# A change to a kernel

A Trainium2 kernel in raw Bass. Each change is traced through the code before it is run; then its result is given, and at the end why.

## The inputs

From the reference program:

~~~python
D_MODEL = 1024
BATCH = 1
SEQ = 1024
DEPTH = 1
N_META = 16
CHUNK = 128
HGRN_HEADS = 4
HGRN_HEAD_DIM = 128
HGRN_WIDTH = HGRN_HEADS * HGRN_HEAD_DIM
CONV_GROUPS = 4
CONV_WIDTH_CH = 512
CONV_K = 3
MIX_WIDTH = HGRN_WIDTH + CONV_WIDTH_CH
IN_PROJ_WIDTH = 4 * HGRN_WIDTH + 3 * CONV_WIDTH_CH
N_EXPERTS = 64
TOP_K = 8
EXPERT_FF = 256
SHARED_FF = 256
ROUTED_SCALE = 2.5
EXPERT_BLOCK = 128
EPS = 1e-6
kernel_name = 'hymba_hgrn2_shortconv_moe'
_drawn_inputs = setup_inputs
def setup_inputs(seed: int = 0) -> dict:
    key = jax.random.key(seed)
    ks = jax.random.split(key, 20)
    nrm = jax.random.normal
    return {
        'x': nrm(ks[0], (BATCH, SEQ, D_MODEL), jnp.float32),
        'meta_tokens': nrm(ks[1], (N_META, D_MODEL), jnp.float32),
        'norm_mix_g': 1.0 + 0.02 * nrm(ks[2], (DEPTH, D_MODEL), jnp.float32),
        'w_in': nrm(ks[3], (DEPTH, D_MODEL, IN_PROJ_WIDTH), jnp.float32) * D_MODEL ** -0.5,
        'lb_table': 0.5 * nrm(ks[4], (DEPTH + 1, HGRN_WIDTH), jnp.float32),
        'hgrn_norm_g': 1.0 + 0.02 * nrm(ks[5], (DEPTH, HGRN_WIDTH), jnp.float32),
        'conv_w': nrm(ks[6], (DEPTH, CONV_K, CONV_WIDTH_CH), jnp.float32) * CONV_K ** -0.5,
        'conv_norm_g': 1.0 + 0.02 * nrm(ks[7], (DEPTH, CONV_WIDTH_CH), jnp.float32),
        'w_out': nrm(ks[8], (DEPTH, MIX_WIDTH, D_MODEL), jnp.float32) * MIX_WIDTH ** -0.5,
        'norm_ffn_g': 1.0 + 0.02 * nrm(ks[9], (DEPTH, D_MODEL), jnp.float32),
        'w_router': nrm(ks[10], (DEPTH, D_MODEL, N_EXPERTS), jnp.float32) * D_MODEL ** -0.5,
        'router_bias': 0.01 * nrm(ks[11], (DEPTH, N_EXPERTS), jnp.float32),
        'w_gate_e': nrm(ks[12], (DEPTH, N_EXPERTS, D_MODEL, EXPERT_FF), jnp.float32) * D_MODEL ** -0.5,
        'w_up_e': nrm(ks[13], (DEPTH, N_EXPERTS, D_MODEL, EXPERT_FF), jnp.float32) * D_MODEL ** -0.5,
        'w_down_e': nrm(ks[14], (DEPTH, N_EXPERTS, EXPERT_FF, D_MODEL), jnp.float32) * EXPERT_FF ** -0.5,
        'w_gate_s': nrm(ks[15], (DEPTH, D_MODEL, SHARED_FF), jnp.float32) * D_MODEL ** -0.5,
        'w_up_s': nrm(ks[16], (DEPTH, D_MODEL, SHARED_FF), jnp.float32) * D_MODEL ** -0.5,
        'w_down_s': nrm(ks[17], (DEPTH, SHARED_FF, D_MODEL), jnp.float32) * SHARED_FF ** -0.5,
        'norm_final_g': 1.0 + 0.02 * nrm(ks[18], (D_MODEL,), jnp.float32),
    }
def setup_inputs(seed=0):
    import zlib
    import numpy as np
    out = dict(_drawn_inputs(seed))
    spreads = {}
    factors = {}
    for name, (base, spread) in spreads.items():
        noise = np.random.default_rng([zlib.crc32(name.encode()), seed]).standard_normal(out[name].shape)
        drawn = base * np.exp(spread * noise) if base else spread * noise
        out[name] = __import__('jax').numpy.asarray(drawn.astype(out[name].dtype))
    for name, factor in factors.items():
        out[name] = (out[name] * factor).astype(out[name].dtype)
    return out
~~~

## The kernel

This version passes the check below. Parts that the changes do not touch are left out, as marked.

~~~python
import itertools
import concourse.bass as bass
from concourse import mybir
from contextlib import ExitStack
F32 = mybir.dt.float32
F32R = mybir.dt.float32r
I32 = mybir.dt.int32
ALU = mybir.AluOpType
ACT = mybir.ActivationFunctionType
P = 128
D = 1024
KT = D // P
T = 1024
TT = T // P
META = 16
ALL = META + T
# ... lines 17 to 23 left out
CAP = 160
CAP1 = CAP - P
QUARTERS = P // CAP1
DQ = D // QUARTERS
ITEMS = E_N + (T * TOPK) // CAP + 3
RUNS = CAP // CAP1
MORE = -(-T // CAP) - 1
# ... lines 31 to 37 left out
        self.engine, self.sem, self.base, self.k = engine, sem, 0, 0
# ... lines 39 to 50 left out
def shared(nc, tensors):
    with ExitStack() as ctx:
        return [ctx.enter_context(nc.sbuf_tensor(name, shape, F32R)) for name, shape in tensors]
def setup(nc, ctx, ins, K):
    def sb(name, shape, dt=F32):
        return ctx.enter_context(nc.sbuf_tensor(name, shape, dt))
    K.ident = sb("ident", [P, P])
    K.ones = sb("ones", [P, P])
    K.tab = sb("tables", [P, max((3 + RUNS) * ITEMS, 2 * HW)])
    K.idx = K.tab[:, 0:ITEMS].bitcast(I32)
    K.gate = [K.tab[:, (1 + k) * ITEMS:(2 + k) * ITEMS] for k in range(2)]
    K.quart = K.tab[:, 3 * ITEMS:(3 + RUNS) * ITEMS].bitcast(I32)
    K.expert = sb("expert", [1, ITEMS], I32)
    K.pairs = sb("pairs", [1, 1], I32)
    K.eps = sb("eps", [P, 1])
# ... lines 66 to 77 stand in the diff
    x = ins["x"].rearrange("b (j p) n -> p (b j) n", p=P)
    def keep(name, shape, dt=F32):
        return ctx_out.enter_context(nc.sbuf_tensor(name, shape, dt))
    (WI0,) = shared(nc, (("wi_high", [P, KT, HW]),))
    K.G = keep("G", [P, HEADS, T])
    (WI1,) = shared(nc, (("wi_low", [P, KT, HW]),))
    K.QO = keep("QO", [P, HEADS, T])
    K.V = K.place[:, 0:HEADS * ALL].rearrange("p (c t) -> p c t", t=ALL)
    K.ng = keep("ng", [P, 2, HEADS])
    with ExitStack() as ctx:
        def sb(name, shape, dt=F32):
            return ctx.enter_context(nc.sbuf_tensor(name, shape, dt))
        def ps(name, shape):
            return ctx.enter_context(nc.psum_tensor(name, shape, F32))
        sem = lambda n: ctx.enter_context(nc.semaphore(n))
# ... lines 93 to 96 left out
        xt = K.place[:, 0:(TT + 1) * D].rearrange("p (j n) -> p j n", n=D)
        junk = K.place[:, (TT + 1) * D:(TT + 2) * D]
        xs = [K.place[:, (TT + 2 + i) * D:(TT + 3 + i) * D] for i in range(2)]
        (XP,) = shared(nc, (("xn_parts", [P, 2, D]),))
        XN = sb("xn", [P, 2, D])
# ... lines 102 to 110 left out
        (WLO,) = shared(nc, (("w_low", [P, 2, D]),))
        WB = sb("wbuf", [P, 2, D])
        wbuf = [chunk(WB[:, i, :]) for i in range(2)]
        WS = [[chunk(m[:, k, :]) for k in two] for two, m in (((2, 3), K.WF), ((0, 1), K.WQ))]
        WC = [[chunk(m[:, k, :]) for k in range(2)] for m in (K.WF, WLO)]
        raws = [K.place[:, (2 + i) * D:(3 + i) * D] for i in range(2)]
# ... lines 117 to 136 left out
        DD, WW = ([spare[:, 2 * D + HW * (2 * k + i):2 * D + HW * (2 * k + i + 1)].rearrange("p (h t) -> p h t", h=HEADS)
# ... lines 138 to 163 left out
        blank, fill = xs[0], xs[1][:, 0:2 * CAP].rearrange("p (c w) -> p c w", w=2)
        tbl_rows = tbl_d.rearrange("(i c) w -> i (c w)", c=CAP)
# ... lines 166 to 170 left out
        block = ctx.enter_context(nc.Block())
# ... lines 172 to 191 left out
        def _(sp):
# ... lines 193 to 217 left out
            for a in range(T, T + CAP, P):
                n = min(P, T + CAP - a)
                sp.dma_start(xn2_d[a:a + n, :], blank[0:n, :]).then_inc(s_blanks, 16)
                sp.dma_start(acc_d[a:a + n, :], blank[0:n, :]).then_inc(s_blanks, 16)
            with sp.Fori(1, L1) as i:
                for s, col in ((0, COL_F), (1, COL_Q)):
                    sp.wait_ge(s_wsl, i * 2 + (NI + s - 1))
                    sp.sem_inc(s_t, 1)
                    sp.dma_start(wbuf[s], w_in[:, :, bass.ds(i * P + col, P)]).then_inc(s_w[s], 16)
        @block.gpsimd
        def _(pool):
# ... lines 229 to 235 left out
            def load_late(h, k):
                col = (COL_CV, COL_CV + HW, COL_GB + HW, COL_GB)[k]
                pool.dma_start(raws[k % 2].rearrange("p (t n) -> p t n", t=KT), w_in[:, :, bass.ds(h * P + col, P)]).then_inc(s_pw[k % 2], 16)
            for k in range(2):
                load_late(0, k)
            def store_late(h, k):
                pool.wait_ge(s_pl, h * 4 + (k + 1))
                pool.sem_inc(s_t, 1)
                pool.dma_start(parts_d[:, bass.ds(h * 4 + k, 1), :, :], duo[k % 2].rearrange("p (o k) n -> p o k n", o=1)) \
# ... lines 245 to 247 left out
            pool.iota(fill[:, :, 0], [[1, CAP]], base=T, channel_multiplier=0, allow_small_or_imprecise_dtypes=True).then_inc(s_blank, 1)
# ... lines 249 to 310 left out
        def _(pe):
# ... lines 312 to 315 left out
            def turned(c):
                n = rows_of(c)
                pe.wait_ge(s_xs, c + 1)
                if c >= 2:
                    pe.wait_ge(s_ev, c - 1)
                rows = xs[c % 2][0:n, :].rearrange("p (k t) -> p t k", t=KT)
                for t in range(KT):
                    last = pe.transpose(pt[2 * (c % 2) + t // 4][:, t % 4, 0:n], rows[:, t, :], K.ident[0:n, 0:n])
                last.then_inc(s_tr, 1)
            def values(j):
# ... lines 326 to 328 left out
                for t in range(KT):
# ... lines 330 to 336 left out
                    if j == 0 and t == KT // 2 - 1:
                        turned(1)
# ... lines 339 to 345 left out
            turned(0)
            for j in range(TT):
                values(j)
                if j + 2 <= TT:
                    turned(j + 2)
# ... lines 351 to 450 left out
        def _(act):
            def root(c):
# ... lines 453 to 459 left out
                act.activation(junk[0:n, :], xt[0:n, j, :], ACT.Square,
                               accum_out=ss[0:n, j:j + 1]).then_inc(s_ss, 1)
                act.wait_ge(s_ss, c + 1)
                act.activation(rstd[0:n, j:j + 1], ss[0:n, j:j + 1], ACT.Sqrt, bias=K.eps[0:n, 0:1], scale=1.0 / D).then_inc(s_rt, 1)
# ... lines 464 to 539 left out
            def group(h, r, g):
                if r == 0:
                    out = C[:, BLOCKS[g]] if g < 3 else K.V[:, bass.ds(h, 1), BLOCKS[g - 3]]
                    return out, part_bank(g % 3)
                tokens = slice(512 * (g % 2), 512 * (g % 2) + 512)
                return B[:, tokens] if g < 2 else K.G[:, bass.ds(h, 1), tokens], bank[g % 2][:, :]
            def store_f(i, base):
                act.wait_ge(s_mm, base + 1)
                act.sem_inc(s_t, 1)
                last = act.copy(FM[:, bass.ds(i, 1), :], bankm[:, 0:META])
                for b in range(3):
# ... lines 551 to 555 left out
                    if n:
                        last = act.copy(FP[:, first:first + n, bass.ds(i, 1), :], src.rearrange("p (c o t) -> p c o t", c=n, o=1))
                    last.then_inc(s_out, 1)
            def store_q(i, base, b):
                store(base, 4 + b, K.QO[:, bass.ds(i, 1), 512 * b:512 * b + 512], bank[b][:, :])
# ... lines 561 to 593 left out
            def turn(h, r, ahead):
# ... lines 595 to 603 left out
                act.copy(VC[:, :, :].rearrange("p h v -> p (h v)"), VT[:, bass.ds(i, 1), :])
# ... lines 605 to 630 left out
                if ahead:
                    act.wait_ge(s_ww, (i + 1) * len(LEVELS))
                    act.sem_inc(s_t, 1)
                    act.copy(QS[:, :, :], K.QO[:, :, bass.ds(i * P + P, P)]).then_inc(s_cp, 1)
                act.wait_ge(s_o, i + 1)
                act.sem_inc(s_t, 1)
                act.copy(K.QO[:, :, bass.ds(i * P, P)], o_ps[:, :, :]).then_inc(s_oev, 1)
# ... lines 638 to 643 left out
        def _(dve):
# ... lines 645 to 736 left out
            dve.wait_ge(s_blanks, 16 * (-(-TABLE_ROWS // P) + 2 * -(-CAP // P)))
# ... lines 738 to 760 left out
            def turn(i, ahead):
# ... lines 762 to 795 left out
                for l in range(1, NL):
# ... lines 797 to 807 left out
                    if ahead and l == 1:
                        clamp(P, FP[:, bass.ds(i + 1, 1), :, :].rearrange("p o h t -> p (o h) t"))
# ... lines 810 to 814 left out
                if ahead:
                    sums(P, i + 3)
                    dve.sem_inc(s_kq, 1)
                dve.wait_ge(s_st, i + 2)
                dve.wait_ge(s_o, i + 1)
                for h in range(HEADS):
                    last = stt(ST[:, h, :], ST[:, h, :], blast[:, h:h + 1], st_ps[:, h, :], ALU.mult, ALU.add)
                step(last)
                dve.sem_inc(s_stk, 1)
            with dve.Fori(0, HEADS - 1) as h:
                step.enter(h, 40)
                for r in range(2):
                    turn(h * 2 + r, True)
# ... lines 828 to 833 stand in the diff
    G, YC = K.G, K.V[:, :, META:ALL]
    with ExitStack() as ctx:
        def sb(name, shape, dt=F32):
            return ctx.enter_context(nc.sbuf_tensor(name, shape, dt))
        def ps(name, shape):
            return ctx.enter_context(nc.psum_tensor(name, shape, F32))
        sem = lambda n: ctx.enter_context(nc.semaphore(n))
        wo = sb("wo", [P, KT, D])
        wds = K.SW[:, 4 * D:6 * D].rearrange("p (f n) -> p f n", f=2)
        gffn = K.SW[:, 6 * D:7 * D]
        H = [K.SW[:, 7 * D:8 * D], sb("H1", [P, D])[:, :]] + K.slot
        NH = len(H)
        wgs, wus = (K.SW[:, 2 * k * D:2 * (k + 1) * D].rearrange("p (t f) -> p t f", t=KT) for k in range(2))
        work = K.place[:, HEADS * ALL:2 * HEADS * ALL]
        R = [work[:, i * D:i * D + D].rearrange("p (h t) -> p h t", h=2 * HEADS) for i in range(2)]
        X2 = [work[:, (2 + i) * D:(3 + i) * D] for i in range(2)]
        sg = [K.place[:, 2 * HEADS * ALL + i * HW:2 * HEADS * ALL + i * HW + HW].rearrange("p (h t) -> p h t", h=HEADS)
              for i in range(2)]
        junk = K.place[:, 2 * HEADS * ALL + 2 * D:2 * HEADS * ALL + 3 * D]
        tail = K.place[:, 2 * HEADS * ALL + 3 * D:]
        wr = tail[:, 0:KT * E_N].rearrange("p (t n) -> p t n", t=KT)
        bias = tail[:, KT * E_N:(KT + 1) * E_N]
        sh = sb("sh", [P, 2 * TT])
        SC, BI, RE, MK, MS, GT, SL = (sb(n, [P, E_N]) for n in ("SC", "BI", "RE", "MK", "MS", "GT", "SL"))
        T1, trash = (K.SW[:, 8 * D + k * E_N:8 * D + (k + 1) * E_N] for k in range(2))
        e0 = sb("e0", [P, E_N])
        m8, s8 = sb("m8", [P, TOPK]), sb("s8", [P, TOPK])
        gs = sb("gs", [P, 1])
        si = sb("si", [P, TT * TOPK], I32)
        pay = sb("pay", [P, TT, TOPK, 2])
        before = K.place[:, 5 * KT * FF:5 * KT * FF + P]
        sgs, hs = sb("sgs", [P, 2, P]), tail[:, KT * E_N + 128:KT * E_N + 128 + 2 * P].rearrange("p (f t) -> p f t", f=2)
        quarter, lowi, rowc, pidx = (sb(n, [P, 1]) for n in ("quarter", "lowi", "rowc", "pidx"))
        rowi = sb("rowi", [ITEMS, 1], I32)
        twos = tail[0:1, (KT + 1) * E_N:(KT + 1) * E_N + 32]
        late = wo[:, 0:2, :].rearrange("p c n -> p (c n)")
        tbl = late[0:ITEMS, 0:2 * CAP].rearrange("i (c w) -> i c w", w=2)
        tbx = late[0:ITEMS, 320:320 + RUNS * P].rearrange("i (s a c) -> i s a c", s=RUNS, c=CAP1)
        tgx = late[0:ITEMS, 320 + RUNS * P:320 + (RUNS + 1) * P].rearrange("i (a c) -> i a c", c=CAP1)
        cnt, ext, inc, le, zero = (late[:, 1152 + k * E_N:1152 + (k + 1) * E_N] for k in range(5))
        tex, base, rw, exf = (late[:, 1536 + 16 * k:1536 + 16 * k + 1] for k in range(4))
        pr, tj = late[0:1, 1600:1601], late[0:1, 1616:1648]
        ms = [ps(f"ms{i}", [P, HEADS, P]) for i in range(2)]
        op = [ps(f"op{k}", [P, 512]) for k in range(2)]
        td = [ps(f"td{i}", [P, 4, P]) for i in range(2)]
        gub = ps("gub", [P, 4, P])
        sm = ps("sm", [P, 4 * E_N])
        s_w, s_ws = sem("router_in"), sem("shared_in")
        s_wo, s_c = [sem(f"wo_in{i}") for i in range(2)], sem("gffn_in")
        s_h = [sem(f"h_in{i}") for i in range(NH)]
        s_k0, s_k = sem("patterns_cleared"), sem("patterns_set")
# ... lines 885 to 888 left out
        s_t2, s_e2 = sem("xn2_turned"), sem("xn2_kept")
        s_xw = [sem(f"xn2_written{i}") for i in range(2)]
        s_lg, s_sc, s_mk, s_ga, s_rk, s_sl = (sem(n) for n in ("logits", "scores_r", "chosen", "gates_r", "ranks", "ranks_read"))
        s_pay, s_sca, s_ti = sem("payload"), sem("table_scattered"), sem("table_in")
        s_gu, s_sg, s_hs, s_yd, s_a = (sem(n) for n in ("shared_gate_up", "sig_shared", "hidden_shared", "shared_out", "acc_tile"))
        s_ao = K.s_ao
        s_all, s_ct, s_row, s_er = sem("all_chosen"), sem("counted"), sem("item_rows"), sem("experts_row")
        s_tx, s_tp, s_pre = sem("rest_repeated"), sem("table_turned"), sem("first_weights_in")
        s_d = sem("dve_steps2")
        block = ctx.enter_context(nc.Block())
        xn2v = xn2_d[0:T, :].rearrange("(j p) n -> p j n", p=P)
        accv = acc_d[0:T, :].rearrange("(j p) n -> p j n", p=P)
# ... lines 901 to 907 stand in the diff
            return ms[0] if j == TT - 2 else gub
        def hs_of(j):
            return junk[:, 0:2 * P].rearrange("p (f t) -> p f t", f=2) if j == TT - 1 else hs
        @block.sync
        def _(sp):
            for k in range(2):
                sp.dma_start(wo[:, :, 512 * k:512 * k + 512], w_out[:, :, 512 * k:512 * k + 512]).then_inc(s_wo[k], 16)
            sp.dma_start(H[0], x[:, 0, :]).then_inc(s_h[0], 16)
            sp.dma_start(gffn[:, :], ins["norm_ffn_g"].to_broadcast([P, D])).then_inc(s_c, 16)
            sp.dma_start(wr, ins["w_router"].rearrange("l (p t) n -> p (l t) n", t=KT)).then_inc(s_w, 16)
            sp.dma_start(bias, ins["router_bias"].to_broadcast([P, E_N])).then_inc(s_w, 16)
            for j in range(1, NH):
# ... lines 920 to 923 left out
            def write_acc(j):
                sp.wait_ge(s_a, j + 1)
                sp.dma_start(accv[:, j, :], H[j % NH]).then_inc(s_ag if j in SLOT_TILES else s_ao, 16)
# ... lines 927 to 945 left out
        def _(pool):
# ... lines 947 to 949 left out
            pool.iota(e0[:, :], [[CHUNKS * CAP, E_N]], base=1, channel_multiplier=0, allow_small_or_imprecise_dtypes=True).then_inc(s_k, 1)
# ... lines 951 to 954 left out
            pool.wait_ge(s_k0, 3)
            pool.affine_select(out=before[:, :], in_=before[:, :], compare_op=ALU.is_gt, fill=0.0,
                               base=0, pattern=[[1, P]], channel_multiplier=-1).then_inc(s_k, 1)
            for j in range(TT):
                for k in range(TOPK):
                    pool.wait_ge(s_pay, j * TOPK + k + 1)
                    pool.indirect_dma_start(tbl_d, bass.IndirectOffsetOnAxis(ap=si[:, j * TOPK + k:j * TOPK + k + 1], axis=0),
                                            pay[:, j, k, :], None).then_inc(s_sca, 16)
            pool.wait_ge(s_row, 1)
            pool.wait_ge(s_sca, 16 * TT * TOPK)
            pool.indirect_dma_start(tbl.rearrange("i c w -> i (c w)"), None, tbl_rows,
                                    bass.IndirectOffsetOnAxis(ap=rowi[:, :], axis=0)).then_inc(s_ti, 16)
# ... lines 967 to 975 stand in the diff
            done = {"turn": 0, "down": 0}
            def means(j):
                pe.wait_ge(s_sq, j + 1)
                if j:
                    pe.wait_ge(s_rt, j)
                for k in range(2):
                    last = pe.matmul(ms[k][:, :, :].rearrange("p h t -> p (h t)"), K.ones[:, :],
                                     R[j % 2][:, HEADS * k:HEADS * k + HEADS, :].rearrange("p h t -> p (h t)"), start=True, stop=True)
                last.then_inc(s_ms, 1)
            def project(j, half, part):
                pe.wait_ge(s_y, 2 * j + part + 1)
                if part == 0:
# ... lines 988 to 992 left out
                for h in range(HEADS):
                    c, y = (h, K.QO) if part else (HEADS + h, YC)
                    last = pe.matmul(op[half][:, :], y[:, h, rows], wo[:, c, 512 * half:512 * half + 512],
                                     start=(part == 0 and h == 0), stop=(part == 1 and h == HEADS - 1))
                if part:
                    last.then_inc(s_op, 1)
            def turn(j):
# ... lines 1000 to 1002 left out
                if done["down"]:
                    pe.wait_ge(s_a, done["down"])
# ... lines 1005 to 1026 left out
            def hidden_free(j):
                if j == 0:
                    pe.wait_ge(s_ws, 48)
                else:
                    pe.wait_ge(s_hs, j if gu_of(j) is gub and gu_of(j - 1) is gub else j - 1)
            def hidden(j):
                hidden_free(j)
                for part in range(4):
                    hidden_part(j, part)
            def hidden_part(j, part):
                out, w, f = gu_of(j), (wgs, wus)[part // 2], part % 2
                for t in range(KT):
                    last = pe.matmul(out[:, part, :], w[:, t, f * P:f * P + P], K.xT[:, t, j * P:j * P + P],
                                     start=(t == 0), stop=(t == KT - 1))
                if part == 3:
                    last.then_inc(s_gu, 1)
            def down(j):
                pe.wait_ge(s_hs, j + 1)
                pe.wait_ge(s_e2, done["turn"])
                if j:
                    pe.wait_ge(s_a, j)
                for half in range(2):
                    out = td[half][:, :, :].rearrange("p a n -> p (a n)")
                    for f in range(2):
                        last = pe.matmul(out, hs_of(j)[:, f, :], wds[:, f, 512 * half:512 * half + 512], start=(f == 0), stop=(f == 1))
                    last.then_inc(s_yd, 1)
                done["down"] += 1
            means(0)
            for j in range(TT):
# ... lines 1056 to 1064 left out
                    turn(j - 1)
                    project(j, 1, 0)
                project(j, 1, 1)
                if j >= 1:
                    logits(j - 1)
                if j + 1 in SOON:
                    project(j + 1, 0, 0)
                if j >= LAG:
                    hidden(j - LAG)
                if j == TT - 1:
                    turn(j)
                if j >= 1:
                    ranks(j - 1)
# ... lines 1078 to 1095 stand in the diff
                out = ms[1][:, s, 0:ITEMS] if s < RUNS - 1 else op[0][:, 0:ITEMS]
                last = pe.transpose(out, tbx[:, s, :, :].rearrange("i a c -> i (a c)"), K.ident[0:ITEMS, 0:ITEMS])
            last.then_inc(s_tp, 1)
            for k in range(2):
                pe.transpose(op[1][:, k * ITEMS:(k + 1) * ITEMS], tbl[:, 0:P, k], K.ident[0:ITEMS, 0:ITEMS])
# ... lines 1101 to 1108 stand in the diff
        def _(act):
            def squares(j):
                if j >= 2:
                    act.wait_ge(s_y, 2 * j - 2)
                act.activation(R[j % 2][:, 0:HEADS, :], K.QO[:, :, j * P:j * P + P], ACT.Square)
                act.activation(R[j % 2][:, HEADS:2 * HEADS, :], YC[:, :, j * P:j * P + P], ACT.Square).then_inc(s_sq, 1)
            def roots(j):
                act.wait_ge(s_ms, j + 1)
                for k in range(2):
                    last = act.activation(R[j % 2][:, HEADS * k:HEADS * k + HEADS, :], ms[k][:, :, :], ACT.Sqrt,
                                          bias=K.eps[:, 0:1], scale=1.0 / P)
                last.then_inc(s_rt, 1)
            def keep(j):
# ... lines 1122 to 1125 left out
            def row_squares(j):
# ... lines 1127 to 1129 left out
                act.activation(junk, H[j % NH], ACT.Square, accum_out=sh[:, j:j + 1]).then_inc(s_s2, 1)
                act.wait_ge(s_s2, j + 1)
                act.activation(sh[:, TT + j:TT + j + 1], sh[:, j:j + 1], ACT.Sqrt, bias=K.eps[:, 0:1], scale=1.0 / D).then_inc(s_r2, 1)
# ... lines 1133 to 1170 left out
        def _(dve):
# ... lines 1172 to 1236 left out
            def shared_hidden(j):
                dve.wait_ge(s_sg, j + 1)
                gu = gu_of(j)
                step(tt(sgs[:, :, :], sgs[:, :, :], gu[:, 0:2, :], ALU.mult))
                if 0 < j < TT - 1:
                    dve.wait_ge(s_yd, 2 * j)
                tt(hs_of(j)[:, :, :], sgs[:, :, :], gu[:, 2:4, :], ALU.mult).then_inc(s_hs, 1)
            def accumulate(j):
                for half in range(2):
                    dve.wait_ge(s_yd, 2 * j + half + 1)
                    cols = slice(512 * half, 512 * half + 512)
                    last = tt(H[j % NH][:, cols], H[j % NH][:, cols], td[half][:, :, :].rearrange("p a n -> p (a n)"), ALU.add)
                last.then_inc(s_a, 1)
# ... lines 1250 to 1252 left out
            for j in range(TT):
# ... lines 1254 to 1262 left out
                if j >= LAG + 1:
                    accumulate(j - LAG - 1)
# ... lines 1265 to 1271 left out
            step(ts(ext, cnt, float(CAP), None, ALU.is_gt))
            for m in range(2, MORE + 1):
                step(stt(ext, cnt, float(m * CAP), ext, ALU.is_gt, ALU.add))
            step(nc.vector.tensor_tensor_scan(inc, ext, zero, 0.0, ALU.add, ALU.add))
            step(ts(le, inc, pidx[:, 0:1], None, ALU.is_le))
            step(nc.vector.reduce_sum(tex, le, mybir.AxisListType.X))
            step(tt(le, le, inc, ALU.mult))
            step(nc.vector.reduce_max(base, le, mybir.AxisListType.X))
            step(ts(rw, tex, float(CHUNKS), rowc[:, 0:1], ALU.mult, ALU.add))
            step(tt(rw, rw, base, ALU.subtract))
            step(ts(rowi[:, :], rw[0:ITEMS, :], float(TABLE_ROWS - 1), None, ALU.min))
            step(ts(exf, tex, float(E_N - 1), lowi[:, 0:1], ALU.min, ALU.add))
            dve.sem_inc(s_row, 1)
            step(ts(tj, twos, inc[0:1, E_N - 1:E_N], None, ALU.is_lt))
            step(nc.vector.reduce_sum(pr, tj, mybir.AxisListType.X))
            step(ts(K.pairs[:, :], pr, float(E_N // 2 - 1), None, ALU.add))
# ... lines 1288 to 1294 stand in the diff
            nc.vector.tensor_copy(tbx[:, :, :, :], tbl[:, :, 0].rearrange("i (s o c) -> i s o c", s=RUNS, o=1)
# ... lines 1296 to 1301 stand in the diff
            step(ts(by_run[:, RUNS - 1, :], op[0][:, 0:ITEMS], float(QUARTERS), quarter[:, 0:1], ALU.mult, ALU.add))
            dve.sem_inc(s_ix, 1)
            dve.wait_ge(s_tp, 2)
            nc.vector.tensor_copy(K.idx, op[1][:, 0:ITEMS])
            for k in range(2):
# ... lines 1307 to 1312 stand in the diff
            ins["w_up_e"].rearrange("l e (p t) f -> p (l e) t f", t=KT),
            ins["w_down_e"].rearrange("l e (f p) n -> p (l e) f n", p=P))
def phase_experts(nc, ins, K, xn2_d, acc_d, out):
    weights = expert_weights(ins)
    WR = K.WR
    with ExitStack() as ctx:
        def sb(name, shape, dt=F32):
            return ctx.enter_context(nc.sbuf_tensor(name, shape, dt))
        def ps(name, shape):
            return ctx.enter_context(nc.psum_tensor(name, shape, F32))
        sem = lambda n: ctx.enter_context(nc.semaphore(n))
        two = range(2)
# ... lines 1325 to 1331 stand in the diff
        HL = [sb(f"hidr{i}", [P, 2, P], F32R) for i in two]
        YE = [sb(f"YE{i}", [P, D]) for i in two]
        YF = [sb(f"YF{i}", [P, DQ]) for i in two]
        gi = [sb(f"gi{i}", [P, RUNS], I32) for i in two]
        si = [(sb(f"sia{i}", [P, 1], I32), sb(f"sib{i}", [P, 1], I32)) for i in two]
        quarters_d = xn2_d.rearrange("r (b n) -> (r b) n", b=QUARTERS)
        acc_q = acc_d.rearrange("r (j n) -> (r j) n", j=QUARTERS)
        gu = [ps(f"gu{f}", [P, 2, CAP]) for f in two]
        yp = [ps(f"ype{h}", [P, 512]) for h in two]
        yr = ps("yrest", [P, DQ])
        s_raw = [[sem(f"weights_in{i}{k}") for k in range(3)] for i in two]
        s_dhi, s_dlo = sem("down_high"), sem("down_low")
# ... lines 1344 to 1350 stand in the diff
        A = [sb(f"A{j}", [P, D]) for j in range(TT)]
        junk = [sb(f"junkf{i}", [P, D]) for i in two]
        ss, rt = sb("ssf", [P, TT]), sb("rtf", [P, TT])
        gf = sb("gf", [P, D])
        s_a = [sem(f"acc_in{j}") for j in range(4)]
        s_gf, s_s, s_r, s_rc, s_o, s_out = sem("gfinal_in"), sem("squares_f"), sem("roots_f"), sem("recips_f"), sem("rows_f"), sem("out_written")
        accv = acc_d[0:T, :].rearrange("(j p) n -> p j n", p=P)
        outv = out.rearrange("b (j p) n -> p (b j) n", p=P)
        turn = {e: sem(f"turn_{e}") for e in ("sp", "pool", "dve", "act")}
        block = ctx.enter_context(nc.Block())
        LIMIT = ITEMS // 2 - 1
        LANDED = 16 * RUNS
        def pairs(engine):
            return engine.value_load(K.pairs[0:1, 0:1], min_val=E_N // 2 - 1, max_val=LIMIT - 1)
        @block.sync
        def _(sp):
            def load(n, q, matrices):
                e = sp.value_load(K.expert[0:1, bass.ds(n, 1)], min_val=0, max_val=E_N - 1)
                for k in matrices:
                    src = weights[k]
# ... lines 1371 to 1378 left out
                    sp.dma_start(WR[q][k][:, :].rearrange("p (o t f) -> p o t f", o=1, t=src.shape[2]), src[:, bass.ds(e, 1), :, :]) \
                        .then_inc(s_raw[q][k], 16)
            for q in two:
                for k in two:
# ... lines 1383 to 1386 left out
            sp.dma_start(gf[:, :], ins["norm_final_g"].rearrange("(o n) -> o n", o=1).to_broadcast([P, D])).then_inc(s_gf, 16)
            last = pairs(sp)
            with sp.Fori(0, last) as i:
                for q in two:
# ... lines 1391 to 1395 left out
            for j in range(TT):
                if j >= 4:
                    sp.wait_ge(s_a[j - 4], 16)
                sp.dma_start(A[j][:, :], accv[:, j, :]).then_inc(s_a[j % 4], 16)
            for j in range(TT):
                sp.wait_ge(s_o, j + 1)
                sp.dma_start(outv[:, j, :], A[j][:, :]).then_inc(s_out, 16)
            sp.wait_ge(s_out, 16 * TT)
        @block.gpsimd
        def _(pool):
            def gather(q, n):
                pool.wait_ge(s_gi, n - 1)
                pool.sem_inc(turn["pool"], 1)
                pool.wait_ge(s_xk, n - 1)
                pool.sem_inc(turn["pool"], 1)
                gather_runs(q, [gi[q][:, s:s + 1] for s in range(RUNS)])
            def gather_runs(q, index):
                for s in range(RUNS):
                    pool.indirect_dma_start(XQ[q][:, s * DQ:(s + 1) * DQ], None, quarters_d,
                                            bass.IndirectOffsetOnAxis(ap=index[s], axis=0),
                                            bounds_check=QUARTERS * T - 1, oob_is_err=False).then_inc(s_g[q], 16)
            def rest_rows(n, q):
                pool.wait_ge(s_yk, n + 2)
                pool.sem_inc(turn["pool"], 1)
                pool.indirect_dma_start(acc_q, bass.IndirectOffsetOnAxis(ap=si[q][1][:, :], axis=0), YF[q][:, :], None,
                                        compute_op=ALU.add,
                                        bounds_check=QUARTERS * T - 1, oob_is_err=False).then_inc(s_ad, 16)
            def add_rows(n, q, ending):
# ... lines 1424 to 1428 left out
                if not ending:
                    rest_rows(n, q)
                pool.wait_ge(s_ya, n * 2 + 4)
                pool.sem_inc(turn["pool"], 1)
                pool.indirect_dma_start(acc_d, bass.IndirectOffsetOnAxis(ap=si[q][0][:, :], axis=0), YE[q][:, :], None,
                                        compute_op=ALU.add,
                                        bounds_check=T - 1, oob_is_err=False).then_inc(s_ad, 16)
                if ending:
                    rest_rows(n, q)
            def turn_(i, q, ahead):
                n = i * 2 + q
                if ahead >= 2:
# ... lines 1441 to 1447 stand in the diff
            last = pairs(pool)
            for q in two:
                turn_(0, q, 2)
            with pool.Fori(1, last) as i:
                for q in two:
                    turn_(i, q, 2)
            for q in two:
                turn_(last, q, 1)
            turn_(last + 1, 0, 0)
            for q in two:
                pool.wait_ge(s_g[q], last * LANDED + 2 * LANDED)
                pool.sem_inc(turn["pool"], 1)
            pool.wait_ge(s_ad, last * 64 + 96)
            pool.sem_inc(turn["pool"], 1)
        @block.tensor
        def _(pe):
            pe.sem_inc(s_y, 3)
            def gate_up(q, n, f, loads):
                if n is not None:
                    pe.wait_ge(s_gk, n * 2 + (f - 1))
                for k in two:
                    if f == 0:
# ... lines 1470 to 1476 stand in the diff
                pe.wait_ge(s_dlo, n + 1)
                pe.wait_ge(s_he, n * 2 + 2)
                raw = WR[q][2][:, :].rearrange("p (f n) -> p f n", f=2)
                for f in two:
                    for j in range(QUARTERS):
                        last = pe.matmul(yr[j * CAP1:(j + 1) * CAP1, :], HF[q][:, f, P:CAP], raw[:, f, j * DQ:(j + 1) * DQ],
                                         start=(f == 0), stop=(f == 1), tile_position=(0, j * CAP1))
                last.then_inc(s_yr, 1)
            def down(q, n, g):
                pe.wait_ge(s_ya, n * 2 + (g + 1))
                high, low = (W[q][:, :].rearrange("p (f n) -> p f n", f=2) for W in (WH, WL))
                cols = slice(512 * g, 512 * g + 512)
                for f in two:
                    hh, hl = HH[q][:, f, :], HL[q][:, f, :]
                    pe.matmul(yp[g][:, :], hh, high[:, f, cols], start=(f == 0), stop=False)
                    pe.matmul(yp[g][:, :], hh, low[:, f, cols], start=False, stop=False)
                    last = pe.matmul(yp[g][:, :], hl, high[:, f, cols], start=False, stop=(f == 1))
                last.then_inc(s_y, 1)
            def turn_(i, q, ahead):
                n = i * 2 + q
                if ahead >= 1:
                    pe.wait_ge(s_xk, n + 2)
# ... lines 1499 to 1501 left out
                for g in two:
                    down(q, n, g)
            pe.wait_ge(s_xk, 1)
# ... lines 1505 to 1507 left out
            with pe.Fori(0, last) as i:
                for q in two:
# ... lines 1510 to 1514 left out
        def _(act):
            act.sem_inc(s_ya, 2)
            act.sem_inc(s_yk, 1)
            def gather_rows(q, n, landed):
                act.wait_ge(s_g[q], landed)
                act.sem_inc(turn["act"], 1)
                act.activation(gi[q][:, :], K.quart[:, bass.ds(n * RUNS, RUNS)], ACT.Copy).then_inc(s_gi, 1)
            def add_index(q, n):
                act.wait_ge(s_free, n + 1)
                act.sem_inc(turn["act"], 1)
                act.activation(si[q][0][:, :], K.idx[:, bass.ds(n, 1)], ACT.Copy)
                act.activation(si[q][1][:, :], K.quart[:, bass.ds(n * RUNS + (RUNS - 1), 1)], ACT.Copy).then_inc(s_si, 1)
# ... lines 1527 to 1530 left out
            def sigmoid(f, n):
                act.wait_ge(s_gu, n * 2 + (f + 1))
                act.activation(SS[:, f, :], gu[f][:, 0, :], ACT.Sigmoid).then_inc(s_ss, 1)
            def evict_rest(q, n):
                act.wait_ge(s_yr, n + 1)
                act.sem_inc(turn["act"], 1)
                act.activation(YF[q][:, :], yr[:, :], ACT.Copy, scale=K.gate[1][:, bass.ds(n, 1)]).then_inc(s_yk, 1)
            def evict(q, n, g):
                act.wait_ge(s_y, n * 2 + (g + 4))
                act.sem_inc(turn["act"], 1)
                act.activation(YE[q][:, 512 * g:512 * g + 512], yp[g][:, :], ACT.Copy, scale=K.gate[0][:, bass.ds(n, 1)]).then_inc(s_ya, 1)
            def turn_(i, q, ahead):
# ... lines 1543 to 1547 left out
                if ahead >= 3:
                    gather_rows(q, n + 4, i * LANDED + 2 * LANDED)
# ... lines 1550 to 1555 left out
                for g in two:
                    evict(q, n, g)
            for q in two:
                gather_rows(q, 2 + q, LANDED)
# ... lines 1560 to 1562 left out
            for q in two:
                turn_(0, q, 3)
            with act.Fori(1, last) as i:
                for q in two:
# ... lines 1567 to 1571 left out
            for j in range(TT):
                act.wait_ge(s_a[j % 4], 16 * (j // 4 + 1))
                if j >= 2:
                    act.wait_ge(s_s, j - 1)
                act.activation(junk[j % 2][:, :], A[j][:, :], ACT.Square, accum_out=ss[:, j:j + 1]).then_inc(s_s, 1)
                act.wait_ge(s_s, j + 1)
                if j == 0:
                    act.wait_ge(s_r, 1)
                act.activation(rt[:, j:j + 1], ss[:, j:j + 1], ACT.Sqrt, bias=K.eps[:, 0:1], scale=1.0 / D).then_inc(s_r, 1)
        @block.vector
        def _(dve):
            step = Chain(dve, s_hc)
            tt = nc.vector.tensor_tensor
            def turned(q, n, landed):
                if n is not None:
# ... lines 1587 to 1594 stand in the diff
            def hidden(f, q, n):
                dve.wait_ge(s_ss, n * 2 + f + 1)
                step(tt(SS[:, f, :], SS[:, f, :], gu[f][:, 0, :], ALU.mult))
                if f == 0:
                    dve.wait_ge(s_y, n * 2 + 1)
                step(tt(HF[q][:, f, :], SS[:, f, :], gu[f][:, 1, :], ALU.mult))
                dve.sem_inc(s_gk, 1)
                step(nc.vector.tensor_copy(HH[q][:, f, :], HF[q][:, f, 0:P]))
                tt(HL[q][:, f, :], HF[q][:, f, 0:P], HH[q][:, f, :].bitcast(F32), ALU.subtract).then_inc(s_he, 1)
            def turn_(i, q, ahead):
                n, o = i * 2 + q, 1 - q
                low_down(q, n)
                if ahead >= 2:
                    turned(q, n + 2, i * LANDED + 2 * LANDED)
# ... lines 1609 to 1616 stand in the diff
            with dve.Fori(0, last) as i:
                step.enter(i, 12)
                for q in two:
                    turn_(i, q, 2)
            step.leave(last)
            turn_(last, 0, 2)
            turn_(last, 1, 1)
            turn_(last + 1, 0, 0)
            dve.wait_ge(s_gf, 16)
            for j in range(TT):
                dve.wait_ge(s_r, j + 2)
                nc.vector.reciprocal(rt[:, j:j + 1], rt[:, j:j + 1]).then_inc(s_rc, 1)
                dve.wait_ge(s_rc, j + 1)
                nc.vector.scalar_tensor_tensor(A[j][:, :], A[j][:, :], rt[:, j:j + 1], gf[:, :], ALU.mult, ALU.mult).then_inc(s_o, 1)
def build(nc, ins, out):
    xn2_d = nc.dram_tensor("xn2_rows", (T + CAP, D), F32, kind="Internal").ap()
    acc_d = nc.dram_tensor("acc_rows", (T + CAP, D), F32, kind="Internal").ap()
    tbl_d = nc.dram_tensor("slot_table", (TABLE_ROWS * CAP, 2), F32, kind="Internal").ap()
    parts_d = nc.dram_tensor("late_parts", (P, 4 * HEADS, 2, D), F32R, kind="Internal").ap()
    class Kept:
        pass
    K = Kept()
    with ExitStack() as ctx:
        setup(nc, ctx, ins, K)
        with ExitStack() as wide:
            (K.XH,) = shared(nc, (("xT_high", [P, KT, ALL]),))
            K.xT = wide.enter_context(nc.sbuf_tensor("xT", [P, KT, ALL], F32))[:, :, 0:T]
            with ExitStack() as mix:
                (K.XL,) = shared(nc, (("xT_low", [P, KT, ALL]),))
                K.SW = mix.enter_context(nc.sbuf_tensor("SW", [P, KT * ALL], F32))
# ... lines 1647 to 1651 left out
def kernel(**inputs):
# ... lines 1653 to 1661 left out
    out = nc.dram_tensor("out_0", (1, T, D), F32, kind="ExternalOutput").ap()
# ... lines 1663 to 1665 left out
~~~

## The check

Each version is built for the chip and then run in the instruction-level simulator with its race detector on. The run must end, and the outputs must be finite and agree with the reference within bounds. A version can fail by a data race, a semaphore race, a deadlock, NaN or inf, wrong values, a read of memory that it has not written, or a refusal by the build. The simulator fills memory that was never written with NaN and refuses most reads of bytes that still belong to an earlier tile.

## Change 1, to the kernel above

~~~diff
--- before.py
+++ after.py
@@ -66,12 +66,14 @@
     (K.WF,) = shared(nc, (("wf_parts", [P, 4, D]),))
     K.wi = sb("wi", [P, KT, HW])
     slots = K.wi[:, :, :].rearrange("p t n -> p (t n)")
-    K.XQ = [slots[:, i * RUNS * DQ:(i + 1) * RUNS * DQ] for i in range(2)]
+    K.XQ = [slots[:, i * RUNS * DQ:(i + 1) * RUNS * DQ] for i in (0, 2)]
+    K.XS0 = slots[:, RUNS * DQ:2 * RUNS * DQ].rearrange("p (t c) -> p t c", t=KT)
     K.slot = [slots[:, i * D:i * D + D] for i in range(4)]
     (K.WQ,) = shared(nc, (("wq_parts", [P, 6, D]),))
     K.place = sb("place", [P, 2 * 3 * KT * FF])
     K.s_g = [ctx.enter_context(nc.semaphore(f"gathered{i}")) for i in range(2)]
     K.s_ao = ctx.enter_context(nc.semaphore("acc_written"))
+    K.s_xk = ctx.enter_context(nc.semaphore("x_turned"))
     K.WR = [[K.place[:, (3 * i + k) * KT * FF:(3 * i + k + 1) * KT * FF] for k in range(3)] for i in range(2)]
 def phase_front(nc, ctx_out, ins, K, parts_d, xn2_d, acc_d, tbl_d):
     w_in = ins["w_in"].rearrange("l (p t) n -> p (l t) n", t=KT)
@@ -828,6 +830,9 @@
             step.leave(HEADS - 1)
             for r in range(2):
                 turn(2 * HEADS - 2 + r, r == 0)
+def turn_rows(nc, XS, XQ):
+    return nc.vector.transpose(XS.rearrange("p t (s j) -> p s t j", s=RUNS),
+                               XQ.rearrange("p (s i t) -> p s t i", s=RUNS, t=KT))
 def phase_out_route(nc, ins, K, xn2_d, acc_d, tbl_d):
     w_out = ins["w_out"].rearrange("l (c p) n -> p (l c) n", p=P)
     x = ins["x"].rearrange("b (j p) n -> p (b j) n", p=P)
@@ -901,7 +906,7 @@
         tbl_rows = tbl_d.rearrange("(i c) w -> i (c w)", c=CAP)
         N_SET = 5
         LAG = 3
-        SLOT_TILES = (2, 3, 4)
+        SLOT_TILES = (2, 3, 4, 5)
         SOON = (2, 3)
         K.rows_kept = 16 * (TT - len(SLOT_TILES))
         def gu_of(j):
@@ -967,9 +972,10 @@
             pool.wait_ge(s_ag, 16 * len(SLOT_TILES))
             pool.wait_ge(s_ix, 1)
             quarters_d = xn2_d.rearrange("r (b n) -> (r b) n", b=QUARTERS)
-            for s in range(RUNS):
-                pool.indirect_dma_start(K.XQ[0][:, s * DQ:(s + 1) * DQ], None, quarters_d,
-                                        bass.IndirectOffsetOnAxis(ap=K.quart[:, s:s + 1], axis=0)).then_inc(K.s_g[0], 16)
+            for n in range(2):
+                for s in range(RUNS):
+                    pool.indirect_dma_start(K.XQ[n][:, s * DQ:(s + 1) * DQ], None, quarters_d,
+                                            bass.IndirectOffsetOnAxis(ap=K.quart[:, n * RUNS + s:n * RUNS + s + 1], axis=0)).then_inc(K.s_g[n], 16)
             pool.wait_ge(s_ti, 16)
         @block.tensor
         def _(pe):
@@ -1078,18 +1084,18 @@
                 if j >= LAG + 1:
                     down(j - LAG - 1)
             logits(TT - 1)
-            hidden(TT - 3)
+            hidden_free(TT - 3)
+            hidden_part(TT - 3, 0)
             ranks(TT - 1)
+            for part in range(1, 4):
+                hidden_part(TT - 3, part)
             down(TT - 4)
             pe.wait_ge(s_all, 1)
             pe.matmul(sm[:, 2 * E_N:3 * E_N], K.ones[:, :], MS[:, :], start=True, stop=True).then_inc(s_ct, 1)
             hidden(TT - 2)
-            down(TT - 3)
             pe.wait_ge(s_row, 1)
             pe.matmul(op[0][0:1, 0:ITEMS], exf[0:ITEMS, :], K.ident[0:ITEMS, 0:ITEMS], start=True, stop=True).then_inc(s_er, 1)
-            hidden_free(TT - 1)
-            hidden_part(TT - 1, 0)
-            hidden_part(TT - 1, 1)
+            down(TT - 3)
             pe.wait_ge(s_ti, 16)
             pe.wait_ge(s_tx, 1)
             for s in range(RUNS):
@@ -1101,8 +1107,7 @@
             pe.wait_ge(s_tx, 2)
             pe.transpose(op[1][:, 2 * ITEMS:3 * ITEMS], tgx[:, :, :].rearrange("i a c -> i (a c)"),
                          K.ident[0:ITEMS, 0:ITEMS]).then_inc(s_tp, 1)
-            hidden_part(TT - 1, 2)
-            hidden_part(TT - 1, 3)
+            hidden(TT - 1)
             down(TT - 2)
             down(TT - 1)
         @block.scalar
@@ -1288,7 +1293,6 @@
             shared_hidden(TT - 3)
             accumulate(TT - 4)
             shared_hidden(TT - 2)
-            accumulate(TT - 3)
             dve.wait_ge(s_er, 1)
             step(nc.vector.tensor_copy(K.expert[:, :], op[0][0:1, 0:ITEMS]))
             dve.wait_ge(s_ti, 16)
@@ -1296,6 +1300,7 @@
                                   .to_broadcast([ITEMS, RUNS, QUARTERS, CAP1])).then_inc(s_tx, 1)
             nc.vector.tensor_copy(tgx[:, :, :], tbl[:, P:CAP, 1].rearrange("i (o c) -> i o c", o=1)
                                   .to_broadcast([ITEMS, QUARTERS, CAP1])).then_inc(s_tx, 1)
+            accumulate(TT - 3)
             dve.wait_ge(s_tp, 1)
             by_run = K.quart.rearrange("p (n s) -> p s n", s=RUNS)
             ts(by_run[:, 0:RUNS - 1, :], ms[1][:, :, 0:ITEMS], float(QUARTERS), quarter[:, 0:1], ALU.mult, ALU.add)
@@ -1307,6 +1312,8 @@
                 nc.vector.tensor_copy(K.gate[k], op[1][:, (1 + k) * ITEMS:(2 + k) * ITEMS])
             shared_hidden(TT - 1)
             accumulate(TT - 2)
+            dve.wait_ge(K.s_g[0], 16 * RUNS)
+            turn_rows(nc, K.XS0, K.XQ[0]).then_inc(K.s_xk, 1)
             accumulate(TT - 1)
 def expert_weights(ins):
     return (ins["w_gate_e"].rearrange("l e (p t) f -> p (l e) t f", t=KT),
@@ -1325,7 +1332,7 @@
         WH = [sb(f"WH{i}", [P, KT * FF], F32R) for i in two]
         WL = [sb(f"WL{i}", [P, KT * FF], F32R) for i in two]
         XQ = K.XQ
-        XS = sb("XS", [P, 2, KT, CAP])
+        XS = [K.XS0, sb("XS1", [P, KT, CAP])[:, :, :]]
         SS = sb("SS", [P, 2, CAP])
         HF = [sb(f"HF{i}", [P, 2, CAP]) for i in two]
         HH = [sb(f"hidh{i}", [P, 2, P], F32R) for i in two]
@@ -1344,7 +1351,7 @@
         s_gi, s_si = sem("gather_index"), sem("scatter_index")
         s_g = K.s_g
         s_ad, s_free = sem("rows_added"), sem("rows_free")
-        s_xk = sem("x_turned")
+        s_xk = K.s_xk
         s_gu, s_gk = sem("gate_up_done"), sem("gate_up_used")
         s_ss, s_he, s_hc = sem("sig_e"), sem("hidden_e"), sem("hidden_steps")
         s_y, s_ya, s_yr, s_yk = sem("y_done"), sem("y_kept"), sem("rest_done"), sem("rest_stored")
@@ -1441,7 +1448,6 @@
                     gather(q, n + 4)
                 add_rows(n, q, ahead < 2)
             pool.sem_inc(s_free, 2)
-            gather_runs(1, [K.quart[:, RUNS + s:RUNS + s + 1] for s in range(RUNS)])
             for q in two:
                 gather(q, 2 + q)
             pool.wait_ge(K.s_ao, K.rows_kept)
@@ -1470,7 +1476,7 @@
                         pe.wait_ge(s_raw[q][k], loads * 16)
                     raw = WR[q][k][:, :].rearrange("p (t f) -> p t f", t=KT)
                     for t in range(KT):
-                        last = pe.matmul(gu[f][:, k, :], raw[:, t, f * P:f * P + P], XS[:, q, t, :], start=(t == 0), stop=(t == KT - 1))
+                        last = pe.matmul(gu[f][:, k, :], raw[:, t, f * P:f * P + P], XS[q][:, t, :], start=(t == 0), stop=(t == KT - 1))
                 last.then_inc(s_gu, 1)
             def down_rest(q, n):
                 pe.wait_ge(s_yk, n + 1)
@@ -1587,8 +1593,7 @@
                     dve.wait_ge(s_gu, n * 2 - 2)
                 dve.wait_ge(s_g[q], landed)
                 dve.sem_inc(turn["dve"], 1)
-                nc.vector.transpose(XS[:, q, :, :].rearrange("p t (s j) -> p s t j", s=RUNS),
-                                    XQ[q].rearrange("p (s i t) -> p s t i", s=RUNS, t=KT)).then_inc(s_xk, 1)
+                turn_rows(nc, XS[q], XQ[q]).then_inc(s_xk, 1)
             def low_down(q, n):
                 dve.wait_ge(s_dhi, n + 1)
                 tt(WL[q][:, :], WR[q][2][:, :], WH[q][:, :].bitcast(F32), ALU.subtract).then_inc(s_dlo, 1)
@@ -1609,8 +1614,7 @@
                 if ahead >= 1:
                     hidden(0, o, n + 1)
                     hidden(1, o, n + 1)
-            for q in two:
-                turned(q, None, LANDED)
+            turned(1, None, LANDED)
             hidden(0, 0, 0)
             hidden(1, 0, 0)
             last = pairs(dve)
~~~

### Trace

1. The hunks, in order.
- `setup`: `K.XQ` moves to slices 0 and 2 of `slots`; new `K.XS0` takes slice 1; new lasting semaphore `K.s_xk`.
- New helper `turn_rows`: the VectorE transpose.
- `SLOT_TILES` gains 5; touches `rows_kept`, `s_ag`, `s_ao`.
- Route pool: gathers both `XQ[0]` and `XQ[1]`, on `s_g[0]` and `s_g[1]`.
- Route PE: `hidden(TT-3)` split around `ranks`; `down(TT-3)` moves after the `s_er` matmul; `hidden(TT-1)` moves whole after the transposes. Banks `gub`, `ms`, `td`, `op`, `sm`.
- Route DVE: `accumulate(TT-3)` moves after the `tbx`/`tgx` copies; new wait on `s_g[0]` and transpose into `XS0`.
- Experts: `XS` becomes a list; `s_xk` is the lasting one; the first `gather_runs(1, ...)` and `turned(0, None, ...)` are removed.

2. Layout. CAP1 = 32, QUARTERS = 4, DQ = 256, RUNS = 5, so a slice is 1280 elements. `XQ[0]` = [0, 1280), `XS0` = [1280, 2560), `XQ[1]` = [2560, 3840). With HW = 512, `wi` holds 4096 per partition, so all fit and are disjoint. `XS0` as t = 8 gives c = 160 = CAP, the shape the matmul's `XS[q][:, t, :]` needs. SBUF use shrinks by one XS half.

3. Do the new writes land on live `H` slots? `K.slot[i]` = [1024i, 1024i+1024) is `H[2+i]`, NH = 6. Tiles 6 and 7 use `H[0]` and `H[1]`, outside `wi`. `XQ[0]` covers `H[2]`, `H[3]`; `XQ[1]` covers `H[4]`, `H[5]`; `XS0` covers `H[3]`, `H[4]`. `write_acc(j)` reads `H[j]` and increments `s_ag` for j in 2..5. The pool's `pool.wait_ge(s_ag, 16 * len(SLOT_TILES))` now asks 64, the full total, before any gather. `write_acc(5)` waits `s_a >= 6`, so `accumulate(5)` precedes it too. The `XS0` write is behind `dve.wait_ge(K.s_g[0], 80)`, which follows the gathers, which follow `s_ag >= 64`. All three regions are free when written.

4. `rows_kept` = 16·(8−4) = 64; tiles 0, 1, 6, 7 increment `s_ao`, total 64. The count agrees. Tiles 2..5 reach `acc_d` before the pool's route gathers, hence before its accumulating scatters.

5. Is there a cycle in the tail? PE order after the change: `hidden(5)` parts, `down(4)`, `s_ct`, `hidden(6)`, `s_er`, `down(5)`, transposes, `hidden(7)`, `down(6)`, `down(7)`. DVE order: `s_row`, `shared_hidden(5)`, `accumulate(4)`, `shared_hidden(6)`, expert copy, `tbx`/`tgx`, `accumulate(5)`, `s_tp` readers, `shared_hidden(7)`, `accumulate(6)`, transpose, `accumulate(7)`.
- `shared_hidden(6)` waits `s_yd >= 12`, which is `down(5)`.
- `down(5)` now sits behind `pe.wait_ge(s_row, 1)`; `s_row` is raised before `shared_hidden(5)` and needs only the count. `down(5)` needs `s_hs >= 6` and `s_a >= 5`, given by `shared_hidden(5)` and `accumulate(4)`, both ahead of `shared_hidden(6)`.
- The transposes need `s_tx`, raised after `shared_hidden(6)` and `s_er`, both now available.
- `accumulate(5)` needs `s_yd >= 12`, met. `down(6)` needs `s_a >= 6`, met by it.
- The pool needs `s_ag` (SP `write_acc(5)`, after `accumulate(5)`) and `s_ix`; the DVE wait on `s_g[0]` comes after both. SP's order of `write_acc` calls is left out; `write_acc(5)` ahead of 6 and 7 needs nothing behind the new wait, since `accumulate(6)` precedes it and `s_a` counts in tile order.
The printed waits form no cycle. The ScalarE tail is left out.

6. `op[0]` in PSUM: the `s_er` matmul writes it, DVE copies it to `K.expert`, then the run-4 transpose overwrites it. The copy is a `step`, ahead of the `s_tx` increments, and PE waits `s_tx >= 1` before the transposes. That chain is intact. `op[1]` and `ms[1]` lose no wait: the removed lines carried only `hidden_free(7)`, which returns inside `hidden(7)`.

7. `gub`: `hidden_free(5)` waits `s_hs >= 5` before part 0, and parts 1..3 follow in PE order. `s_gu` still rises only at part 3, so no reader touches `gub` earlier. Each part is a complete group, `start=(t == 0)` to `stop`, so `ranks(7)` falls between groups; the Trainium skill page "PSUM — Partial Sum Buffer" says a first matmul clears written-bits, not data, so part 0's result survives. `hidden_free(7)`: `gu_of(6)` is `ms[0]`, so it waits `s_hs >= 6`, the last reader of `gub` being `shared_hidden(5)`. Does `ranks(7)` moving ahead of parts 1..3 lose an order? Its own waits are left out; the only wait ahead of it in `hidden(5)`, `hidden_free(5)`, still precedes it.

8. `td` and `hs`: `down(5)` waits `s_a >= 5` before overwriting `td`, and `s_e2 >= done["turn"]` for the last turn. `accumulate(5)` reads `td` after `s_yd` 11 and 12; `down(6)` waits `s_a >= 6`. The transposes running meanwhile write `ms[1]`, `op[0]`, `op[1]`, other banks. `shared_hidden(6)` rewrites `hs` only after `s_yd >= 12`.

9. Does `XQ[1]`'s early gather have its inputs? It reads `K.quart[:, 5:10]`. `by_run` writes all items, and `s_ix` follows the `step` on run 4; it is the same write and the same wait that serve columns 0..4. The source `xn2_d` must be complete: table rows come from `s_sca` for all tiles, and the waits on `s_xw` are left out. The gather lacks `bounds_check`; filler rows are T..T+159, giving quarter index at most 4·1183+3 = 4735, inside the 4·1184 rows, and those rows are written by `blank`. Finite zeros are gathered.

10. Semaphore counts in experts. `s_g[0]` and `s_g[1]` both enter at 80 = LANDED, as they stood after the removed gather, so `turned(1, None, LANDED)` and the final `last * LANDED + 2 * LANDED` hold. `s_xk` enters at 1 (item 0) and `turned(1)` makes 2. `pe.wait_ge(s_xk, 1)` guards `XS0`; `gather(0, 2)` waits `s_xk >= 1` before refilling `XQ[0]`, `gather(1, 3)` waits 2. `s_xk` is incremented by VectorE alone, in item order. The wait of 80 on `s_g[0]` in the route block is the full total then issued, which the Trainium skill page "DMA: Bandwidth & Descriptors" requires for all data to have landed. Item 2's gather waits `s_xk >= 1` and `s_gi >= 1`, so it cannot fill that count early.

11. Neighbours of the new transpose: `accumulate(6)` writes `H[0]`, `accumulate(7)` writes `H[1]`; neither overlaps `XQ[0]` or `XS0`. Both operands are fp32 SBUF from partition 0, one input, four dims; the pattern for `XS0` has steps 32, 160, 1, equal to the old slice's. `turned(0, 2)` rewrites `XS0` after `s_gu >= 2`, item 0's two gate/up groups. The readers of the `XQ[1]` gather wait `s_g[1] >= 80`.

12. No fault follows from the printed lines. The riskiest new access is the write of `XQ[1]` and `XS0` over `H[3]`..`H[5]`, closed by `pool.wait_ge(s_ag, 16 * len(SLOT_TILES))` with tile 5 added; next comes the tail reorder, whose waits resolve in step 5. The forecast is a pass.

Verdict before the run: it passes the check (chance of passing: 80 in 100).

### Result

The version passed the check. It also gave the right result on a Trainium2 chip.

## Why change 1 passed

A near version read memory that it had not written, or went out of bounds:

~~~text
RuntimeError: Attempt to read data for sbuf tensor XS (id: 88) accessed memory that's potentially conflicting with
  - wo (line 841, 
~~~

From that version to this one (the hunks that bear on the fault; 4 others are left out):

~~~diff
--- before.py
+++ after.py
@@ -67,5 +67,6 @@
     K.wi = sb("wi", [P, KT, HW])
     slots = K.wi[:, :, :].rearrange("p t n -> p (t n)")
-    K.XQ = [slots[:, i * RUNS * DQ:(i + 1) * RUNS * DQ] for i in range(2)]
+    K.XQ = [slots[:, i * RUNS * DQ:(i + 1) * RUNS * DQ] for i in (0, 2)]
+    K.XS0 = slots[:, RUNS * DQ:2 * RUNS * DQ].rearrange("p (t c) -> p t c", t=KT)
     K.slot = [slots[:, i * D:i * D + D] for i in range(4)]
     (K.WQ,) = shared(nc, (("wq_parts", [P, 6, D]),))
@@ -871,5 +872,4 @@
         rowi = sb("rowi", [ITEMS, 1], I32)
         twos = tail[0:1, (KT + 1) * E_N:(KT + 1) * E_N + 32]
-        XS = wo[:, 2:5, :].rearrange("p c n -> p (c n)")[:, 0:2 * KT * CAP].rearrange("p (q t c) -> p q t c", q=2, t=KT)
         late = wo[:, 0:2, :].rearrange("p c n -> p (c n)")
         tbl = late[0:ITEMS, 0:2 * CAP].rearrange("i (c w) -> i c w", w=2)
@@ -1314,5 +1314,5 @@
             accumulate(TT - 2)
             dve.wait_ge(K.s_g[0], 16 * RUNS)
-            turn_rows(nc, XS, K.XQ, 0).then_inc(K.s_xk, 1)
+            turn_rows(nc, K.XS0, K.XQ[0]).then_inc(K.s_xk, 1)
             accumulate(TT - 1)
 def expert_weights(ins):
@@ -1333,4 +1333,5 @@
         WL = [sb(f"WL{i}", [P, KT * FF], F32R) for i in two]
         XQ = K.XQ
+        XS = [K.XS0, sb("XS1", [P, KT, CAP])[:, :, :]]
         SS = sb("SS", [P, 2, CAP])
         HF = [sb(f"HF{i}", [P, 2, CAP]) for i in two]
@@ -1339,9 +1340,4 @@
         YE = [sb(f"YE{i}", [P, D]) for i in two]
         YF = [sb(f"YF{i}", [P, DQ]) for i in two]
-        A = [sb(f"A{j}", [P, D]) for j in range(TT)]
-        junk = [sb(f"junkf{i}", [P, D]) for i in two]
-        gf = sb("gf", [P, D])
-        sb("between", [P, 2888])
-        XS = sb("XS", [P, 2, KT, CAP])
         gi = [sb(f"gi{i}", [P, RUNS], I32) for i in two]
         si = [(sb(f"sia{i}", [P, 1], I32), sb(f"sib{i}", [P, 1], I32)) for i in two]
@@ -1478,5 +1477,5 @@
                     raw = WR[q][k][:, :].rearrange("p (t f) -> p t f", t=KT)
                     for t in range(KT):
-                        last = pe.matmul(gu[f][:, k, :], raw[:, t, f * P:f * P + P], XS[:, q, t, :], start=(t == 0), stop=(t == KT - 1))
+                        last = pe.matmul(gu[f][:, k, :], raw[:, t, f * P:f * P + P], XS[q][:, t, :], start=(t == 0), stop=(t == KT - 1))
                 last.then_inc(s_gu, 1)
             def down_rest(q, n):
~~~

The change moves item 0's transpose into `phase_out_route`, while its first reader, the `gate_up` matmul, runs in `phase_experts`. The buffer has to survive the phase boundary under one name. `K.XS0 = slots[:, RUNS * DQ:2 * RUNS * DQ]` is a view of `wi`, allocated in `setup` and live in both phases, and `XS = [K.XS0, ...]` hands the matmul that same tensor. `XS1` is written by `turned(1, None, LANDED)` before its read.

The near version wrote the rows through `XS = wo[:, 2:5, :]...` and read them through a new `sb("XS", [P, 2, KT, CAP])`, likely steered onto the same address by `sb("between", [P, 2888])`. No printed line writes half 0 through that new tensor before its first read, and the message names the pair: a read of `XS` conflicting with `wo`. The rule is the simulator's refusal to read bytes that still belong to an earlier tile. The message shows it; it does not come from a skill page. That version on a chip: not run.

The new layout has its own risk: `XQ[1]` = [2560, 3840) reaches into `H[5]` = [3072, 4096). `SLOT_TILES = (2, 3, 4, 5)` raises `pool.wait_ge(s_ag, 16 * len(SLOT_TILES))` to 64, so `write_acc(5)` has completed before the gathers. Omitting the 5: not run.

The trace in hindsight. Step 3 closed the overlap with `H[2]`..`H[5]` through `s_ag >= 64`; steps 5 and 10 closed the reorder and the counts. The writer of `XS0` was ordered (steps 3, 10), but no step stated that `wi` keeps one name across both phases, the risk the near version exposes, and step 12 did not rank it.

Steps 5, 7 and 9 rested on left-out lines (SP's `write_acc` order, the ScalarE tail, the waits of `ranks` and `s_xw`); step 2 assumed HW = 512. The pass settles these for the simulator's checks.

To carry over. When a write is moved into an earlier phase and its reader stays in a later one, check that both use a view of one tensor allocated outside both phases, not two tensors laid over one address. Then list the other views of those bytes and find the wait that frees each.
